# A change to a kernel

A Trainium2 kernel in raw Bass. Each change is traced through the code before it is run; then its result is given, and at the end why.

## The inputs

From the reference program:

~~~python
D_MODEL = 2048
BATCH = 1
SEQ = 256
DEPTH = 1
CHUNK = 64
EPS = 1e-6
GMLP_BLOCK = 128
GMLP_WIDTH = D_MODEL // 2
GMLP_GROUPS = 8
GMLP_GROUP_DIM = GMLP_WIDTH // GMLP_GROUPS
HEAD_DIM = 64
N_Q_HEADS = 16
N_KV_HEADS = 4
GQA_GROUP = N_Q_HEADS // N_KV_HEADS
WINDOW = 128
WINDOW_CHUNKS = WINDOW // CHUNK
Q_WIDTH = N_Q_HEADS * HEAD_DIM
KV_WIDTH = N_KV_HEADS * HEAD_DIM
N_BUCKETS = 32
MAX_DISTANCE = 128
D_FF = 4 * D_MODEL
CONV_WIDTH = 3
OFF_U = 0
OFF_V = OFF_U + GMLP_WIDTH
OFF_Q = OFF_V + GMLP_WIDTH
OFF_K = OFF_Q + Q_WIDTH
OFF_KV = OFF_K + KV_WIDTH
OFF_GA = OFF_KV + KV_WIDTH
OFF_GB = OFF_GA + D_MODEL
IN_COLS = OFF_GB + D_MODEL
kernel_name = "hybrid_gmlp_swa_sink_block"
_drawn_inputs = setup_inputs
def setup_inputs(seed: int = 0) -> dict:
    key = jax.random.key(seed)
    ks = jax.random.split(key, 20)
    f32 = jnp.float32
    nrm = lambda k, shp, sc: jax.random.normal(k, shp, f32) * sc
    return {
        "x": nrm(ks[0], (BATCH, SEQ, D_MODEL), 1.0),
        "ln_pre_mix": 1.0 + nrm(ks[1], (D_MODEL,), 0.05),
        "w_in": nrm(ks[2], (D_MODEL, IN_COLS), D_MODEL ** -0.5),
        "ln_v_g": 1.0 + nrm(ks[3], (GMLP_WIDTH,), 0.05),
        "ln_v_b": nrm(ks[4], (GMLP_WIDTH,), 0.02),
        "w_spatial": nrm(ks[5], (GMLP_GROUPS, GMLP_BLOCK, GMLP_BLOCK), GMLP_BLOCK ** -0.5),
        "b_spatial": 1.0 + nrm(ks[6], (GMLP_GROUPS, GMLP_BLOCK), 0.1),
        "rel_bias": nrm(ks[7], (N_BUCKETS, N_Q_HEADS), 0.2),
        "sinks": nrm(ks[8], (N_Q_HEADS,), 0.5),
        "w_a_out": nrm(ks[9], (GMLP_WIDTH, D_MODEL), GMLP_WIDTH ** -0.5),
        "w_b_out": nrm(ks[10], (Q_WIDTH, D_MODEL), Q_WIDTH ** -0.5),
        "w_o": nrm(ks[11], (D_MODEL, D_MODEL), D_MODEL ** -0.5),
        "ln_post_mix": 1.0 + nrm(ks[12], (D_MODEL,), 0.05),
        "ln_pre_ffn": 1.0 + nrm(ks[13], (D_MODEL,), 0.05),
        "w_up": nrm(ks[14], (D_MODEL, 2 * D_FF), D_MODEL ** -0.5),
        "conv_w": nrm(ks[15], (CONV_WIDTH, 2 * D_FF), CONV_WIDTH ** -0.5),
        "w_down": nrm(ks[16], (D_FF, D_MODEL), D_FF ** -0.5),
        "ln_post_ffn": 1.0 + nrm(ks[17], (D_MODEL,), 0.05),
    }
def setup_inputs(seed=0):
    import zlib
    import numpy as np
    out = dict(_drawn_inputs(seed))
    spreads = {}
    factors = {'ln_v_b': 5.617, 'sinks': 8.0}
    for name, (base, spread) in spreads.items():
        noise = np.random.default_rng([zlib.crc32(name.encode()), seed]).standard_normal(out[name].shape)
        drawn = base * np.exp(spread * noise) if base else spread * noise
        out[name] = __import__('jax').numpy.asarray(drawn.astype(out[name].dtype))
    for name, factor in factors.items():
        out[name] = (out[name] * factor).astype(out[name].dtype)
    return out
~~~

## The kernel

This version passes the check below. Parts that the changes do not touch are left out, as marked.

~~~python
import math
from contextlib import ExitStack
import concourse.bass as bass
from concourse import mybir
ALU = mybir.AluOpType
ACT = mybir.ActivationFunctionType
AX = mybir.AxisListType
F32 = mybir.dt.float32
F32R = mybir.dt.float32r
P = 128
S = 256
T = S // P
D = 2048
KD = D // P
# ... lines 15 to 17 left out
HD = 64
HQ = 16
HKV = 4
REP = HQ // HKV
QW = HQ * HD
KVW = HKV * HD
BUCKETS = 32
FF = 4 * D
EPS = 1e-6
OFF_V = GW
OFF_Q = 2 * GW
OFF_GA = OFF_Q + QW + 2 * KVW
REL = 192
UNIT = 2048
HALF = UNIT // 2
RAW = 4
RING = 4
GC = 256
# ... lines 36 to 43 stand in the diff
N_GATE = N_U + 2 * 2 * GW // GC
N_Y = N_GATE + 2 * 2 * 2 * D // GC
N_WO = N_Y + 2 * 2 * D // GC
N_UP = N_WO + 2 * KD
N_DOWN = N_UP + 2 * 2 * 2 * FF // GC
N_END = N_DOWN + 2 * FF // P
G_QKV = 0
G_U = G_QKV + (QW + 2 * KVW) // GC
G_GATE = G_U + GW // GC
G_Y = G_GATE + 2 * D // GC
G_UP = G_Y + 2 * D // GC
G_END = G_UP + 2 * FF // GC
XPIECES = ((0, 1), (1, 2), (2, 3), (3, 4), (4, 6), (6, 8), (8, 16))
def block_program(nc, x, x_t, pre_gains, w_in, ln_v_g, ln_v_b, w_spatial, b_spatial, rel_bias, sinks, w_a_out, w_b_out,
                  w_o, ln_post_mix, w_up, conv_w, w_down, ln_post_ffn, bucket_onehot, out):
    x = x.rearrange("b s d -> (b s) d")
    out = out.rearrange("b s d -> (b s) d")
    bias_rows = nc.dram_tensor("bias_rows", (CHUNK, HQ * REL), F32, kind="Internal").ap()
# ... lines 62 to 65 left out
    with ExitStack() as ctx:
        def sb(name, shape, dt=F32):
            return ctx.enter_context(nc.sbuf_tensor(name, shape, dt))
        def sem(name):
            return ctx.enter_context(nc.semaphore(name))
        raw = sb("raw", [P, RAW, UNIT])
        w_hi = sb("w_hi", [P, RING, HALF], F32R)
        w_lo_padded = sb("w_lo", [P, RING, HALF + P], F32R)
        w_lo = w_lo_padded[:, :, 0:HALF]
        w_lo_shifted = [w_lo_padded[:, slot, 2:2 + HALF] for slot in range(RING)]
        actT = sb("actT", [P, KD, 2, S], F32R)
        xs = sb("xs", [P, 2, RING, S], F32R)
# ... lines 78 to 140 left out
        forms = actT[:].rearrange("p k a s -> p (k a s)")
        B1, B2, BT, BLK = 0, 512, 1536, 512
        b_hi, b_lo = forms[:, 0:7 * BLK], forms[:, 7 * BLK:14 * BLK]
        s_hi, s_lo = forms[:, 7168:7680], forms[:, 7680:8192]
        a_hi, a_lo = a_parts[:, 0, :], a_parts[:, 1, :]
        pair_hi, pair_lo = b_hi[:, 0:2 * BLK], b_lo[:, 0:2 * BLK]
        b22_parts = ((b_hi[:, 2 * BLK:BT], b_lo[:, 2 * BLK:BT]), (forms[:, 14 * BLK:15 * BLK], forms[:, 15 * BLK:16 * BLK]))
# ... lines 148 to 157 left out
        def two(v):
            return v.rearrange("p (b c) -> p b c", b=2)
        def quarters(block):
            return block.rearrange("p (a b c) -> p a b c", a=2, b=2)
# ... lines 162 to 168 left out
        raw_landed = [sem(f"raw_landed{i}") for i in range(RAW)]
# ... lines 170 to 182 left out
        hi_ready = sem("hi_ready")
        lo_ready = sem("lo_ready")
        half_used = sem("half_used")
        copied = sem("copied")
        summed = sem("summed")
# ... lines 188 to 238 left out
        form_summed = sem("form_summed")
        form_hi = sem("form_hi")
        form_lo = sem("form_lo")
# ... lines 242 to 254 left out
        x_lo_landed = [sem(f"x_lo_landed{i}") for i in range(RING // 2)]
# ... lines 256 to 259 left out
        LAST_SQ, LAST_SUM = (22, 23), (24, 25)
# ... lines 261 to 267 left out
        SUMS, HALVES_HI = 7, 5
        class Sweep:
            def __init__(self, index, start, units, sevens, src, sums, s123, s4, p_bank, behind=None, block_sums=None):
                self.index, self.start, self.units, self.sevens = index, start, units, sevens
                self.src, self.sums, self.s123, self.s4, self.p_bank = src, sums, s123, s4, p_bank
                self.stored = FIRST[0] if index == 1 else 0
                self.block_sums = sums if block_sums is None else block_sums
                self.place = behind.place + 2 * (behind.units - len(behind.sevens)) if behind else 0
                self.ring_start = behind.ring_start if behind else start
                self.middle = range(sevens[0], sevens[-1] + 1)
                self.left = range(sevens[-1] + 1, units)
                self.done = (behind.done if behind else []) + [start + 2 * u + j + 1 for u in range(units)
                                                               if u not in sevens for j in range(2)]
                self.sevens_done = start + 2 * sevens[-1] + 2
        WO_SEVENS = (3, 5)
        wo_sweep = Sweep(0, N_WO, KD // 2, WO_SEVENS, gates, wo_sums, wo_s123, wo_s4, 0)
        down0 = Sweep(1, N_DOWN, FF // P // 2, DOWN_SEVENS[0], ffT, yn[0], None, None, 0)
        down1 = Sweep(2, N_DOWN + FF // P, FF // P // 2, DOWN_SEVENS[1], ffT, yn[1], None, None, 4, behind=down0, block_sums=sums1)
        FORMS = (0, len(WO_SEVENS), len(WO_SEVENS) + len(DOWN_SEVENS[0]))
        class Unit:
            def __init__(self, sweep, u):
                self.sweep = sweep
                self.k = 2 * u
                self.before = sweep.start + 2 * u
                self.slot = u % RAW
                self.landed = 16 * (self.before // 2 // RAW + 1)
                sevens = [x for x in sweep.sevens if x < u]
                self.forms = FORMS[sweep.index] + len(sevens)
                self.place = sweep.place + 2 * (u - len(sevens))
                self.freed = sweep.start + 2 * (sevens[-1] + 1 if sevens else 0)
                self.seven = u in sweep.sevens
                self.first = u == sweep.sevens[0]
                self.last = u == sweep.sevens[-1]
                self.early_sums = self.first or self.seven and u - 2 not in sweep.sevens
            def free_at(self, j):
                place = self.place + j
                return self.sweep.done[place - RING] if place >= RING else self.sweep.ring_start + place - RING + 1
        WO_SUMS, WO_HALVES, DOWN_SUMS, DOWN_HI, DOWN_LO = SUMS * FORMS[1], HALVES_HI * FORMS[1], 3, 4, 3
        class DownUnit(Unit):
# ... lines 307 to 312 stand in the diff
                used = [w.start + 2 * v + 2 for w in (down0, down1) for v in w.sevens]
                self.part_free = used[n - 2] if n > 1 else N_DOWN
                self.last_seven_done = used[n - 1] if n else N_DOWN
                self.pair = self.place % RING // 2
                before = [Unit(w, v) for w in (down0, down1)[:sweep.index] for v in range(w.stored, STORED)
                          if v not in w.sevens and (w is not sweep or v < u)]
                self.x_lo_at = 16 * (1 + sum(v.place % RING // 2 == self.pair for v in before))
        CONV = 6
        YS = 3
        def head_at(i):
            return i // REP * REP + i % 2 * 2 + i % REP // 2
        def att_base(kv, n):
            return kv * sum(ATT) + n * ATT[0]
        block = ctx.enter_context(nc.Block())
        @block.sync
        def _(sp):
            def load(m, slot, src):
                if not (isinstance(m, int) and m == 0):
                    sp.wait_ge(lo_ready, 8 * m + (2 * slot - 6))
                dst = raw[:, slot, :].rearrange("p (k c) -> p k c", k=src.shape[1])
                sp.dma_start(dst, src).then_inc(raw_landed[slot], 16)
# ... lines 334 to 343 left out
            for c in range(2):
                sp.dma_start(raw[:, 0, c * 512:(c + 1) * 512], w_in[:, 0, OFF_V + c * 512:OFF_V + (c + 1) * 512])\
                  .then_inc(first_half_landed[c], 16)
            load_x(1)
            for c, landed in enumerate((second_half_landed, raw_landed[0])):
                sp.dma_start(raw[:, 0, HALF + c * 512:HALF + (c + 1) * 512],
                             w_in[:, 1, OFF_V + c * 512:OFF_V + (c + 1) * 512]).then_inc(landed, 16)
            for k, landed in ((2, third_half_landed), (3, raw_landed[1])):
                load_x(k)
                sp.dma_start(raw[:, 1, k % 2 * HALF:(k % 2 + 1) * HALF], w_in[:, k, OFF_V:OFF_V + SW]).then_inc(landed, 16)
# ... lines 354 to 380 left out
            for s in range(RAW):
                sp.wait_ge(lo_ready, N_UP + 2 * s - 6)
                both = w_up[:, 4 * s:4 * s + 4, :].rearrange("p k (g c) -> p g k c", g=2)[:, :, :, 0:GC]
                sp.dma_start(raw[:, s, :].rearrange("p (g k c) -> p g k c", g=2, k=4), both).then_inc(raw_landed[s], 16)
# ... lines 385 to 395 left out
            def load_token_forms(unit):
                parts = token_forms[unit.k // 2, :, :]
                if unit.seven:
                    if unit.part_landed > 16:
                        sp.wait_ge(half_used, unit.part_free)
                    sp.dma_start(s_parts[:, unit.part, :].bitcast(F32), parts[:, P:12 * P]).then_inc(s_parts_landed[unit.part], 16)
# ... lines 402 to 405 left out
            for sweep in (down0, down1):
                for u in range(sweep.units):
                    unit = DownUnit(sweep, u)
                    sp.wait_ge(lo_ready, unit.before - 6)
                    sp.dma_start(raw[:, unit.slot, :].rearrange("p (k c) -> p k c", k=2),
                                 w_down[:, unit.k:unit.k + 2, (sweep.index - 1) * SW:sweep.index * SW])\
                      .then_inc(raw_landed[unit.slot], 16)
# ... lines 413 to 418 left out
            sp.wait_ge(lo_ready, down1.sevens_done)
# ... lines 420 to 442 left out
        def _(act):
            def split(m, h, fresh=False, free=None):
                if fresh and h == 2:
                    act.wait_ge(third_half_landed, 16)
                else:
                    act.wait_ge(raw_landed[h // 2], 16 * m + 16)
                if not fresh:
                    act.wait_ge(half_used, 8 * m + (h - RING + 1 if free is None else free))
                act.activation(w_hi[:, h % RING, :], raw[:, h // 2, h % 2 * HALF:(h % 2 + 1) * HALF], ACT.Copy)\
                   .then_inc(hi_ready, 1)
            def split_xs(m, h, src, free=None):
                act.wait_ge(half_used, 8 * m + (h - RING + 1 if free is None else free))
                act.activation(xs[:, 0, h % RING, :], src, ACT.Copy)
                split(m, h, free=free)
            def copy_out(g, bank, used):
                act.wait_ge(half_used, used)
                if not (isinstance(g, int) and g == 0):
                    act.wait_ge(summed, g)
# ... lines 461 to 466 left out
            def split_rows(which, before, quarter):
                for k in range(4 * quarter, 4 * quarter + 4):
                    act.wait_ge(tr_done, before + k + 1)
                    act.activation(actT[:, k, 0, :], ps[:, 4 + k % 4, 0:S], ACT.Copy, scale=gvec[:, which, k:k + 1])\
                       .then_inc(hi_split, 1)
            def split_early(m, h):
                act.wait_ge(raw_landed[h // 2], 16 * m + 16)
                act.activation(early_hi[h], raw[:, h // 2, h % 2 * HALF:(h % 2 + 1) * HALF], ACT.Copy).then_inc(hi_ready, 1)
            def split_first_rows(which, before, t):
                tokens = slice(t * P, (t + 1) * P)
                for k in range(4):
                    act.wait_ge(tr_done, before + 4 * t + k + 1)
# ... lines 479 to 482 left out
            def root(col, t, before):
                act.wait_ge(ms_done, before + t + 1)
# ... lines 485 to 491 left out
            for c, ready in enumerate((first_columns_ready, hi_ready)):
                act.wait_ge(first_half_landed[c], 16)
                act.activation(w_hi[:, 0, c * 512:(c + 1) * 512], raw[:, 0, c * 512:(c + 1) * 512], ACT.Copy).then_inc(ready, 1)
            for c, (landed, ready) in enumerate(((second_half_landed, first_columns_ready), (raw_landed[0], hi_ready))):
                act.wait_ge(landed, 16)
# ... lines 497 to 620 left out
            def y_turn(i, first=False):
                m = i + N_Y // 8
                g = 4 * i + G_Y
                for h in range(8):
# ... lines 625 to 642 left out
                    if h == (4 if first else 3):
                        if first:
                            act.wait_ge(scaled, G_Y)
                        for off in (0, KD):
                            part = gates[:, bass.ds(4 * i + off, 4), :]
                            act.activation(part, part, ACT.Sigmoid).then_inc(sig_done, 1)
# ... lines 649 to 655 left out
            def round_given(unit):
                block = raw[:, unit.slot, :]
                act.wait_ge(raw_landed[unit.slot], unit.landed)
                act.wait_ge(half_used, unit.freed)
                act.activation(b_hi[:, B2:BT], block[:, 2 * BLK:4 * BLK], ACT.Copy).then_inc(form_hi, 1)
                act.activation(b_hi[:, B1:B2], block[:, 0:BLK], ACT.Copy).then_inc(form_hi, 1)
                act.activation(a_hi, given(unit), ACT.Copy).then_inc(form_hi, 1)
            def round_sums(unit):
                n = SUMS * unit.forms
                sums = unit.sweep.sums
                act.wait_ge(form_summed, n + 2)
                act.activation(b_hi[:, BT:BT + 2 * BLK], sums[:, 0, :], ACT.Copy).then_inc(form_hi, 1)
                act.wait_ge(form_summed, n + 6)
                act.activation(s_hi[:, 0:3 * P], unit.sweep.s123, ACT.Copy)
                act.activation(s_hi[:, 3 * P:4 * P], unit.sweep.s4, ACT.Copy).then_inc(form_hi, 1)
                act.wait_ge(form_summed, n + 7)
                act.activation(b_hi[:, BT + 2 * BLK:BT + 4 * BLK], sums[:, 1, :], ACT.Copy).then_inc(hi_ready, 2)
            def b_half(unit, j):
                slot = (unit.place + j) % RING
                act.wait_ge(half_used, unit.free_at(j))
# ... lines 676 to 687 stand in the diff
            def round_block_sums(unit):
                sums = unit.sweep.block_sums
                act.wait_ge(form_summed, unit.summed + 1)
                if unit.turn:
                    act.wait_ge(middle_products_done, unit.turn)
                act.activation(b_hi[:, BT:BT + 2 * BLK], sums[:, 0, :], ACT.Copy).then_inc(form_hi, 1)
                act.wait_ge(form_summed, unit.summed + 3)
                act.wait_ge(half_used, unit.last_seven_done)
                act.activation(b_hi[:, BT + 2 * BLK:BT + 4 * BLK], sums[:, 1, :], ACT.Copy).then_inc(hi_ready, 2)
            def middle(sweep, behind_first=None):
                for u in sweep.middle:
                    unit = Unit(sweep, u) if sweep is wo_sweep else DownUnit(sweep, u)
                    if unit.seven and sweep is wo_sweep:
# ... lines 701 to 712 stand in the diff
                act.activation(sweep.sums[:, 1, 0:BLK], ps[:, sweep.p_bank, :], ACT.Copy).then_inc(u_copied, 1)
            act.wait_ge(br_lo, 4)
            for t in range(T):
                act.dma_start(x2[:, t, :], x[t * P:(t + 1) * P, :]).then_inc(x2_landed[t], 16)
            act.dma_start(gain, ln_post_mix.partition_broadcast(P)).then_inc(small["gain"], 16)
            for h in range(2 * WO_SEVENS[0]):
                b_half(Unit(wo_sweep, h // 2), h % 2)
                if h == 1:
                    copy_out(G_UP - 2, 0, N_WO - 2)
                if h == 3:
                    copy_out(G_UP - 1, 2, N_WO)
            act.wait_ge(y_step, YS * D // GC)
            middle(wo_sweep)
            for h in range(wo_sweep.left[0] * 2, KD):
                if h == KD - 1:
                    copy_p1(wo_sweep)
                b_half(Unit(wo_sweep, h // 2), h % 2)
            for i in range(2):
# ... lines 731 to 780 left out
            def up_turn(it, forms=True, first_forms=False):
                m = it + N_UP // 8
                for h in range(8):
                    split(m, h)
                    if forms and h == 2:
# ... lines 786 to 838 left out
        def _(dve):
            def split(m, h, shifted=True):
                dve.wait_ge(hi_ready, 8 * m + (h + 1))
                lo = w_lo_shifted[h % RING] if shifted else w_lo[:, h % RING, :]
                dve.tensor_tensor(lo, raw[:, h // 2, h % 2 * HALF:(h % 2 + 1) * HALF],
                                  w_hi[:, h % RING, :].bitcast(F32), ALU.subtract).then_inc(lo_ready, 1)
            def split_xs(m, h, src):
                dve.wait_ge(hi_ready, 8 * m + (h + 1))
                dve.tensor_tensor(xs[:, 1, h % RING, :], src, xs[:, 0, h % RING, :].bitcast(F32), ALU.subtract)
                split(m, h, shifted=False)
            def add_out(g, bank, dst):
                dve.wait_ge(copied, g + 1)
                dve.tensor_tensor(dst, ps[:, bank:bank + 2, 0:S], lo_part, ALU.add).then_inc(summed, 1)
            def add_scaled(g, bank, dst):
                add_out(g, bank, dst)
                dve.wait_ge(summed, g + 1)
# ... lines 855 to 859 left out
            def recip(col, t, before):
                dve.wait_ge(rt_done, before + t + 1)
                dve.reciprocal(stat[:, RECIP + col + t:RECIP + col + t + 1], stat[:, ROOT + col + t:ROOT + col + t + 1])\
                   .then_inc(rs_done, 1)
                dve.wait_ge(rs_done, before + t + 1)
            def split_x(k):
# ... lines 866 to 869 left out
                dve.scalar_tensor_tensor(out=actT[:, k, 1, :], in0=xT[:, k, :], scalar=gvec[:, 0, k:k + 1],
                                         in1=actT[:, k, 0, :].bitcast(F32), op0=ALU.mult,
                                         op1=ALU.subtract).then_inc(lo_split, 1)
            def split_rows(which, before, quarter):
                for k in range(4 * quarter, 4 * quarter + 4):
                    dve.wait_ge(hi_split, before + k + 1)
                    dve.scalar_tensor_tensor(out=actT[:, k, 1, :], in0=ps[:, 4 + k % 4, 0:S],
                                             scalar=gvec[:, which, k:k + 1], in1=actT[:, k, 0, :].bitcast(F32),
                                             op0=ALU.mult, op1=ALU.subtract).then_inc(lo_split, 1)
            def split_early(m, h):
                dve.wait_ge(hi_ready, 8 * m + (h + 1))
                dve.tensor_tensor(early_lo[h], raw[:, h // 2, h % 2 * HALF:(h % 2 + 1) * HALF],
                                  early_hi[h].bitcast(F32), ALU.subtract).then_inc(lo_ready, 1)
            def split_first_rows(which, before, t):
                tokens = slice(t * P, (t + 1) * P)
                for k in range(4):
                    dve.wait_ge(hi_split, before + 4 * t + k + 1)
                    dve.scalar_tensor_tensor(out=actT[:, k, 1, tokens], in0=ps[:, 4 + k, tokens],
                                             scalar=gvec[:, which, k:k + 1], in1=actT[:, k, 0, tokens].bitcast(F32),
                                             op0=ALU.mult, op1=ALU.subtract).then_inc(lo_split, 1)
# ... lines 890 to 992 left out
            def gate_turn(kv, n, first=False):
# ... lines 994 to 1028 left out
                dve.tensor_tensor(sc, sc, spread(TOP), ALU.subtract).then_inc(att, 1)
                dve.tensor_tensor(soft[:, SHIFT, :], sink[:, heads], soft[:, TOP, :], ALU.subtract).then_inc(att, 1)
# ... lines 1031 to 1057 left out
            def branch(g, bank, c, which, is_out=False):
                done = YS * c
                if which == 0:
                    if not is_out:
                        add_out(g, bank, ysum)
                    dve.wait_ge(summed, g + 1)
                    dve.tensor_tensor(yprod, ysum, gates[:, bass.ds(2 * c, 2), :], ALU.mult).then_inc(y_step, 1)
                else:
                    dve.wait_ge(y_step, done + 1)
                    add_out(g, bank, ysum)
                    dve.wait_ge(summed, g + 1)
# ... lines 1069 to 1103 left out
            def sweep_out(bank, t, dst, gains, ready, count):
                dve.wait_ge(ready, count)
                dve.tensor_tensor(two(dst), ps[:, bank + 2 * t:bank + 2 * t + 2, :], two(gains), ALU.mult)\
                   .then_inc(sw_out, 1)
            def sum_forms(unit, done):
                n = SUMS * unit.forms
                sweep = unit.sweep
                block = raw[:, unit.slot, :]
                t13, t2, t4 = two(sweep.sums[:, 0, :]), sweep.sums[:, 1, 0:BLK], sweep.sums[:, 1, BLK:2 * BLK]
                b21, b22 = block[:, 2 * BLK:3 * BLK], block[:, 3 * BLK:4 * BLK]
# ... lines 1114 to 1116 left out
                dve.wait_ge(lo_ready, done)
                dve.wait_ge(raw_landed[unit.slot], unit.landed)
                dve.tensor_tensor(s1, a21, a22, ALU.add).then_inc(form_summed, 1)
                dve.tensor_tensor(t13, quarters(block)[:, :, 1, :], quarters(block)[:, 0, :, :], ALU.subtract).then_inc(form_summed, 1)
                dve.wait_ge(form_summed, n + 1)
                dve.tensor_tensor(s2, s1, a11, ALU.subtract).then_inc(form_summed, 1)
                dve.tensor_tensor(s3, a11, a21, ALU.subtract).then_inc(form_summed, 1)
                dve.wait_ge(form_summed, n + 2)
                dve.tensor_tensor(t2, b22, sweep.sums[:, 0, 0:BLK], ALU.subtract).then_inc(form_summed, 1)
                dve.wait_ge(form_summed, n + 3)
                dve.tensor_tensor(sweep.s4, a12, s2, ALU.subtract).then_inc(form_summed, 1)
                dve.wait_ge(form_summed, n + 5)
                dve.tensor_tensor(t4, b21, t2, ALU.subtract).then_inc(form_summed, 1)
            def sum_blocks(unit, done):
                sums = unit.sweep.block_sums
                block = raw[:, unit.slot, :]
                t2, t4 = sums[:, 1, 0:BLK], sums[:, 1, BLK:2 * BLK]
                b21, b22 = block[:, 2 * BLK:3 * BLK], block[:, 3 * BLK:4 * BLK]
                dve.wait_ge(lo_ready, done)
                dve.wait_ge(raw_landed[unit.slot], unit.landed)
                dve.tensor_tensor(two(sums[:, 0, :]), quarters(block)[:, :, 1, :], quarters(block)[:, 0, :, :], ALU.subtract)\
                   .then_inc(form_summed, 1)
                dve.wait_ge(form_summed, unit.summed + 1)
                dve.tensor_tensor(t2, b22, sums[:, 0, 0:BLK], ALU.subtract).then_inc(form_summed, 1)
                dve.wait_ge(form_summed, unit.summed + 2)
                dve.tensor_tensor(t4, b21, t2, ALU.subtract).then_inc(form_summed, 1)
            def rest(lo, full, hi):
                return dve.tensor_tensor(lo, full, hi.bitcast(F32), ALU.subtract)
            def rest_of_given(unit):
                n = HALVES_HI * unit.forms
                dve.wait_ge(form_hi, n + 1)
                rest(b_lo[:, B2:BT], raw[:, unit.slot, 2 * BLK:4 * BLK], b_hi[:, B2:BT]).then_inc(form_lo, 1)
                dve.wait_ge(form_hi, n + 2)
                rest(b_lo[:, B1:B2], raw[:, unit.slot, 0:BLK], b_hi[:, B1:B2]).then_inc(form_lo, 1)
                dve.wait_ge(form_hi, n + 3)
                rest(a_lo, given(unit), a_hi).then_inc(form_lo, 1)
            def rest_of_sums(unit):
                n = HALVES_HI * unit.forms
                sweep = unit.sweep
                dve.wait_ge(form_hi, n + 4)
                rest(b_lo[:, BT:BT + 2 * BLK], sweep.sums[:, 0, :], b_hi[:, BT:BT + 2 * BLK]).then_inc(form_lo, 1)
                dve.wait_ge(form_hi, n + 5)
                rest(s_lo[:, 0:3 * P], sweep.s123, s_hi[:, 0:3 * P])
                rest(s_lo[:, 3 * P:4 * P], sweep.s4, s_hi[:, 3 * P:4 * P]).then_inc(form_lo, 1)
# ... lines 1161 to 1193 stand in the diff
                rest(xs[:, 1, slot, :], unit.sweep.src[:, unit.k + j, :], xs[:, 0, slot, :])
                rest(w_lo[:, slot, :], raw[:, unit.slot, j * HALF:(j + 1) * HALF], w_hi[:, slot, :]).then_inc(lo_ready, 1)
            def middle(sweep):
                for u in sweep.middle:
                    unit, after = Unit(sweep, u), Unit(sweep, u + 1)
                    if unit.seven:
                        if not unit.early_sums:
                            sum_forms(unit, unit.before)
                        rest_of_given(unit)
                        rest_of_sums(unit)
                    else:
                        if after.early_sums:
                            sum_forms(after, unit.before)
                        b_half(unit, 0)
                        b_half(unit, 1)
            def sum_products(sweep):
                u, n = sweep.sums, 4 * sweep.index
                p5, p6, p7 = (ps[:, sweep.p_bank + q, :] for q in (1, 2, 3))
                dve.wait_ge(u_copied, sweep.index + 1)
                dve.tensor_tensor(u[:, 1, BLK:SW], p6, u[:, 1, 0:BLK], ALU.add).then_inc(u_summed, 1)
                dve.wait_ge(u_summed, n + 1)
                dve.tensor_tensor(u[:, 0, 0:BLK], p7, u[:, 1, BLK:SW], ALU.add).then_inc(u_summed, 1)
                dve.tensor_tensor(u[:, 1, BLK:SW], p5, u[:, 1, BLK:SW], ALU.add).then_inc(u_summed, 1)
                dve.wait_ge(u_summed, n + 2)
                dve.tensor_tensor(u[:, 0, BLK:SW], p5, u[:, 0, 0:BLK], ALU.add).then_inc(u_summed, 1)
            def add_sums(sweep, used):
                dve.wait_ge(half_used, used)
                dve.wait_ge(u_summed, 4 * sweep.index + 4)
                for t in range(T):
                    part = two(sweep.sums[:, t, :])
                    dve.tensor_tensor(part, ps[:, 4 + 2 * t:6 + 2 * t, :], part, ALU.add).then_inc(c_summed, 1)
            for h in range(2 * WO_SEVENS[0]):
                unit = Unit(wo_sweep, h // 2)
                if h == 2 * WO_SEVENS[0] - 1:
                    sum_forms(Unit(wo_sweep, WO_SEVENS[0]), unit.before + 1)
                b_half(unit, h % 2)
# ... lines 1230 to 1234 left out
            middle(wo_sweep)
            for h in range(wo_sweep.left[0] * 2, KD):
                if h == KD - 1:
                    sum_products(wo_sweep)
                b_half(Unit(wo_sweep, h // 2), h % 2)
            for i in range(2):
                m = N_WO // 8 + 2 + i
                for h in range(8):
                    split_xs(m, h, gates[:, 8 * i + h, :])
                    if i == 0 and h == 3:
                        add_sums(wo_sweep, 8 * m)
# ... lines 1246 to 1251 left out
            def residual(piece, t, parts=1):
# ... lines 1253 to 1258 left out
                for c0 in range(piece * XC, (piece + 1) * XC, width):
                    part = x1[:, t, c0:c0 + width]
                    dve.scalar_tensor_tensor(out=part, in0=part,
# ... lines 1262 to 1267 left out
            def first_columns_mean(sweep_col, i, sq_count, tot_count):
                dve.wait_ge(sq_done, sq_count)
                part = stat[:, LAST_SUM[i]:LAST_SUM[i] + 1]
                dve.tensor_tensor(part, stat[:, sweep_col + 1:sweep_col + 2], stat[:, sweep_col + T + 1:sweep_col + T + 2],
                                  ALU.add).then_inc(tot_done, 1)
                dve.wait_ge(tot_done, tot_count)
                dve.tensor_scalar(part, part, 1.0 / D, EPS, ALU.mult, ALU.add).then_inc(tot_done, 1)
# ... lines 1275 to 1318 left out
            def conv(g, local, it, src, dst, tile0):
                done = CONV * local
                dve.wait_ge(summed, g + 1)
# ... lines 1322 to 1358 left out
            def sum_tokens(it):
# ... lines 1360 to 1366 left out
                dve.tensor_tensor(s3, a11, a21, ALU.subtract).then_inc(tokens_summed, 1)
                dve.wait_ge(tokens_summed, 4 * it - 7)
                dve.tensor_tensor(s2, s1, a11, ALU.subtract).then_inc(tokens_summed, 1)
                dve.wait_ge(tokens_summed, 4 * it - 5)
                dve.tensor_tensor(s4, a12, s2, ALU.subtract).then_inc(tokens_summed, 1)
            def rest_of_tokens(it):
                dve.wait_ge(tokens_hi, 2 * it - 2)
                dve.tensor_tensor(st_x_lo, ffT[:, bass.ds(2 * it - 4, 2), :], st_x_hi.bitcast(F32), ALU.subtract)
                dve.tensor_tensor(st_s_lo, token_sums[:], st_s_hi.bitcast(F32), ALU.subtract).then_inc(tokens_lo, 1)
# ... lines 1376 to 1394 left out
            def rest_of_u():
                for t in range(T):
                    dve.wait_ge(u_rounded, t + 1)
                    dve.tensor_tensor(u_lo[:, t * SW:(t + 1) * SW], yn[1][:, t, :],
                                      u_hi[:, t * SW:(t + 1) * SW].bitcast(F32), ALU.subtract).then_inc(u_rest, 1)
# ... lines 1400 to 1434 left out
            def result(t, sweep, outs, c0=0, c1=SW):
                dve.wait_ge(sw_out, outs)
                part = x1[:, t, sweep * SW + c0:sweep * SW + c1]
# ... lines 1438 to 1456 left out
        def _(pe):
# ... lines 1458 to 1463 left out
            def half_a(m, h, k0, bank, rows_before):
                early = h < EARLY
                hi, lo = (early_hi[h], early_lo[h]) if early else (w_hi[:, h % RING, :], w_lo[:, h % RING, :])
                pe.wait_ge(hi_ready, 8 * m + (h + 1))
# ... lines 1468 to 1472 left out
                pe.wait_ge(lo_ready, 8 * m + (h + 1))
# ... lines 1474 to 1478 left out
            def wide_of_tile(m, h, t, columns, bank, rows_before):
                tokens = slice(t * P, (t + 1) * P)
                pe.wait_ge(hi_ready, 8 * m + (h + 1))
# ... lines 1482 to 1491 left out
            def narrow_early(m, h, columns, bank):
                pe.wait_ge(lo_ready, 8 * m + (h + 1))
# ... lines 1494 to 1498 left out
            def pair_a(m, h0, k0, k_first, k_last, bank, lo_first=False, branch_lo=False, wide_next=False):
                def run_hi(signal):
                    for h in (h0, h0 + 1):
                        pe.wait_ge(hi_ready, 8 * m + (h + 1))
# ... lines 1503 to 1511 left out
                def run_lo(signal):
                    for h in (h0, h0 + 1):
                        pe.wait_ge(lo_ready, 8 * m + (h + 1))
# ... lines 1515 to 1531 left out
            def half_b(ready, slot, bank, first, last):
                x_hi, x_lo = xs[:, 0, slot, :], xs[:, 1, slot, :]
                pe.wait_ge(lo_ready, ready)
# ... lines 1535 to 1543 left out
            def last_halves(m, between=None, products=None):
                def tile(t, h, columns):
                    tokens = slice(t * P, (t + 1) * P)
                    slot = h % RING
# ... lines 1548 to 1552 left out
                for h in range(4, 8):
                    if products and h == 7:
                        products()
                    pe.wait_ge(lo_ready, 8 * m + (h + 1))
# ... lines 1557 to 1565 left out
            def half_v(k):
                slot = k % RING
# ... lines 1568 to 1571 left out
                else:
                    pe.wait_ge(lo_split, k + 1)
                    pe.wait_ge(hi_ready, k + 1)
                for xpart, wpart in ((x_hi, w_hi), (x_lo, w_hi), (x_hi, w_lo)):
                    if wpart is w_lo:
                        pe.wait_ge(lo_ready, k + 1)
                    elif k < 2 and xpart is x_lo:
                        pe.wait_ge(lo_split, k + 1)
                    for c in range(2):
                        if k < 2 and c == 1 and xpart is x_hi and wpart is w_hi:
                            pe.wait_ge(hi_ready, k + 1)
# ... lines 1583 to 1588 left out
            def bank_free(g):
                if not (isinstance(g, int) and g < 2):
                    pe.wait_ge(summed, g - 1)
# ... lines 1592 to 1677 left out
            for kv in range(HKV):
                for n in range(T):
                    j = 2 * kv + n
                    after = {5: lambda: gate_and_probs(kv, n)}
                    if n == 0:
                        after[1] = lambda: scores_and_values(kv)
                    elif kv == HKV - 1:
                        after[7] = lambda: values(kv)
                    group_turn(j + N_GATE // 8, 2 * j + G_GATE, after)
# ... lines 1687 to 1694 left out
            def b_turn(m, bank, halves, first=False, last=False):
                for h in halves:
                    half_b(8 * m + (h + 1), h % RING, bank, first and h == 0, last and h == 7)
            def seven_products(unit):
                p_bank, c_bank = unit.sweep.p_bank, 4 - unit.sweep.p_bank
                down = unit.sweep is not wo_sweep
                given_hi, given_lo, sums_hi, sums_lo = a_hi, a_lo, s_hi, s_lo
                if down:
                    given_hi = a_parts[:, unit.part, :]
                    parts = s_parts[:, unit.part, :]
# ... lines 1705 to 1708 left out
                    return sums_hi[:, q * P:(q + 1) * P], sums_lo[:, q * P:(q + 1) * P]
                def b(at):
                    return b_hi[:, at:at + BLK], b_lo[:, at:at + BLK]
                def together(products):
                    for x_part, y_part in ((0, 0), (0, 1), (1, 0)):
                        for x, y, bank, alone in products:
                            ins = pe.matmul(ps[:, bank, :], x[x_part], y[y_part],
                                            start=(unit.first and alone and x_part + y_part == 0),
                                            stop=(unit.last and alone and x_part == 1))
                    return ins
                p1 = (a_given(0), b(B1), p_bank, True)
                p2 = (a_given(2), b(B2), c_bank + 2, False)
                p3 = (a_sum(3), b22_parts[unit.part] if down else b(B2 + BLK), c_bank + 3, False)
                p4 = (a_given(1), b(BT + 3 * BLK), c_bank, False)
                p5 = (a_sum(0), b(BT), p_bank + 1, True)
                p6 = (a_sum(1), b(BT + 2 * BLK), p_bank + 2, True)
                p7 = (a_sum(2), b(BT + BLK), p_bank + 3, True)
                if down:
                    pe.wait_ge(form_hi, unit.hi + 3)
                    pe.wait_ge(s_parts_landed[unit.part], unit.part_landed)
                pe.wait_ge(form_lo, unit.lo + 1 if down else HALVES_HI * unit.forms + 3)
                firsts = together((p1, p2))
                if down:
                    firsts.then_inc(first_products_done, 1)
                pe.wait_ge(form_lo, unit.lo + 3 if down else HALVES_HI * unit.forms + 5)
                middles = together((p3, p5, p7))
                if down:
                    middles.then_inc(middle_products_done, 1)
                pe.wait_ge(lo_ready, unit.before + 2)
                together((p4, p6)).then_inc(half_used, 2)
            def ordinary(unit, j, first=False, last=False):
                if unit.sweep is not wo_sweep and unit.stored and j == 0:
                    pe.wait_ge(x_lo_landed[unit.pair], unit.x_lo_at)
                half_b(unit.before + j + 1, (unit.place + j) % RING, 4 - unit.sweep.p_bank, first, last)
            def middle(sweep):
                for u in sweep.middle:
                    unit = Unit(sweep, u) if sweep is wo_sweep else DownUnit(sweep, u)
                    if unit.seven:
                        seven_products(unit)
                    else:
                        ordinary(unit, 0)
                        ordinary(unit, 1)
            for h in range(2 * WO_SEVENS[0]):
                ordinary(Unit(wo_sweep, h // 2), h % 2, first=h == 0)
            pe.wait_ge(summed, G_UP)
            middle(wo_sweep)
            for h in range(wo_sweep.left[0] * 2, KD):
                ordinary(Unit(wo_sweep, h // 2), h % 2, last=h == KD - 1)
# ... lines 1757 to 1791 left out
            for place in range(2, 8):
                half_a(m, place, place // 2 * 4, place % 2 * 2, KD + 4)
                if place in (2, 4):
                    turn_rows(place // 2 + 1)
# ... lines 1796 to 1798 left out
            def add_products():
                pe.wait_ge(u_rest, T)
                for part in (u_hi, u_lo):
                    for bank in range(4):
                        pe.matmul(ps[:, bank, :], ident_r, part[:, bank * BLK:(bank + 1) * BLK], start=False, stop=False)
            for h in range(2 * FIRST[0]):
                ordinary(DownUnit(down0, h // 2), h % 2, first=h == 0)
            pe.wait_ge(summed, G_END)
            middle(down0)
            for h in range(down0.left[0] * 2, FF // P):
                ordinary(DownUnit(down0, h // 2), h % 2, last=h == FF // P - 1)
# ... lines 1810 to 1852 left out
~~~

## The check

Each version is built for the chip and then run in the instruction-level simulator with its race detector on. The run must end, and the outputs must be finite and agree with the reference within bounds. A version can fail by a data race, a semaphore race, a deadlock, NaN or inf, wrong values, a read of memory that it has not written, or a refusal by the build. The simulator fills memory that was never written with NaN and refuses most reads of bytes that still belong to an earlier tile.

## Change 1, to the kernel above

~~~diff
--- before.py
+++ after.py
@@ -36,8 +36,8 @@
 SW = 1024
 STORED = FF // GC - 2
 FIRST = (3, 2)
-DOWN_SEVENS = ((3, 5, 6, 8, 10, 11, 13, 15, 16, 18, 20, 21, 23, 25, 26, 28),
-               (2, 4, 5, 7, 9, 10, 12, 14, 15, 17, 19, 20, 22, 24, 25, 27))
+DOWN_SEVENS = ((3, 5, 6, 8, 9, 11, 13, 14, 16, 17, 19, 21, 22, 24, 25, 27, 29),
+               (2, 4, 5, 7, 8, 10, 12, 13, 15, 16, 18, 20, 21, 23, 24, 26, 28))
 N_VSG = 0
 N_QKV = N_VSG + KD
 N_U = N_QKV + 2 * 2 * (QW + 2 * KVW) // GC
@@ -307,6 +307,8 @@
             def __init__(self, sweep, u):
                 super().__init__(sweep, u)
                 self.stored = sweep.stored <= u < STORED
+                self.second = self.seven and u - 1 in sweep.sevens and u + 1 in sweep.middle and u + 1 not in sweep.sevens
+                self.behind_second = not self.seven and u in sweep.middle and u - 1 in sweep.sevens and u - 2 in sweep.sevens
                 n = self.forms - FORMS[1]
                 self.summed, self.hi, self.lo = WO_SUMS + DOWN_SUMS * n, WO_HALVES + DOWN_HI * n, WO_HALVES + DOWN_LO * n
                 self.turn, self.part, self.part_landed = n, n % 2, 16 * (n // 2 + 1)
@@ -676,12 +678,14 @@
                 act.activation(xs[:, 0, slot, :], unit.sweep.src[:, unit.k + j, :], ACT.Copy)
                 act.wait_ge(raw_landed[unit.slot], unit.landed)
                 act.activation(w_hi[:, slot, :], raw[:, unit.slot, j * HALF:(j + 1) * HALF], ACT.Copy).then_inc(hi_ready, 1)
-            def round_given_blocks(unit):
+            def round_given_blocks(unit, between=None):
                 block = raw[:, unit.slot, :]
                 act.wait_ge(raw_landed[unit.slot], unit.landed)
                 act.wait_ge(half_used, unit.part_free)
                 act.activation(b22_parts[unit.part][0], block[:, 3 * BLK:4 * BLK], ACT.Copy).then_inc(form_hi, 1)
                 act.activation(a_parts[:, unit.part, :], given(unit), ACT.Copy).then_inc(form_hi, 1)
+                if between:
+                    between()
                 if unit.turn:
                     act.wait_ge(first_products_done, unit.turn)
                 act.activation(two(pair_hi), quarters(block)[:, :, 0, :], ACT.Copy).then_inc(form_hi, 1)
@@ -701,12 +705,14 @@
                         round_given(unit)
                         round_sums(unit)
                     elif unit.seven:
-                        round_given_blocks(unit)
+                        after = DownUnit(sweep, u + 1)
+                        round_given_blocks(unit, between=(lambda: b_half(after, 0)) if unit.second else None)
                         round_block_sums(unit)
                         if unit.first and behind_first:
                             behind_first()
                     else:
-                        b_half(unit, 0)
+                        if sweep is wo_sweep or not unit.behind_second:
+                            b_half(unit, 0)
                         b_half(unit, 1)
             def copy_p1(sweep):
                 act.wait_ge(half_used, sweep.sevens_done)
@@ -1161,33 +1167,72 @@
                 dve.wait_ge(hi_ready, unit.before + 2)
                 rest(b_lo[:, BT + 2 * BLK:BT + 4 * BLK], sweep.sums[:, 1, :], b_hi[:, BT + 2 * BLK:BT + 4 * BLK])\
                     .then_inc(lo_ready, 2)
-            def rest_of_given_blocks(unit):
-                block = raw[:, unit.slot, :]
-                dve.wait_ge(form_hi, unit.hi + 3)
-                rest(two(pair_lo), quarters(block)[:, :, 0, :], two(pair_hi)).then_inc(form_lo, 1)
-                rest(b22_parts[unit.part][1], block[:, 3 * BLK:4 * BLK], b22_parts[unit.part][0]).then_inc(form_lo, 1)
-            def rest_of_block_sums(unit):
-                sums = unit.sweep.block_sums
-                dve.wait_ge(form_hi, unit.hi + 4)
-                rest(b_lo[:, BT:BT + 2 * BLK], sums[:, 0, :], b_hi[:, BT:BT + 2 * BLK]).then_inc(form_lo, 1)
-                dve.wait_ge(hi_ready, unit.before + 2)
-                rest(b_lo[:, BT + 2 * BLK:BT + 4 * BLK], sums[:, 1, :], b_hi[:, BT + 2 * BLK:BT + 4 * BLK])\
-                    .then_inc(lo_ready, 2)
+            def stored_half(unit, j):
+                slot = (unit.place + j) % RING
+                dve.wait_ge(hi_ready, unit.before + j + 1)
+                rest(w_lo[:, slot, :], raw[:, unit.slot, j * HALF:(j + 1) * HALF], w_hi[:, slot, :]).then_inc(lo_ready, 1)
             def stored_unit(unit):
                 for j in range(2):
-                    slot = (unit.place + j) % RING
-                    dve.wait_ge(hi_ready, unit.before + j + 1)
-                    rest(w_lo[:, slot, :], raw[:, unit.slot, j * HALF:(j + 1) * HALF], w_hi[:, slot, :]).then_inc(lo_ready, 1)
+                    stored_half(unit, j)
+            def half_behind_second(unit, seven):
+                slot = unit.place % RING
+                dve.wait_ge(hi_ready, seven.before + 1)
+                rest(w_lo[:, slot, :], raw[:, unit.slot, 0:HALF], w_hi[:, slot, :]).then_inc(lo_ready, 1)
+            def block_differences(unit, previous):
+                block = raw[:, unit.slot, :]
+                dve.wait_ge(form_lo, previous.lo + 3)
+                dve.wait_ge(raw_landed[unit.slot], unit.landed)
+                dve.tensor_tensor(two(unit.sweep.block_sums[:, 0, :]), quarters(block)[:, :, 1, :], quarters(block)[:, 0, :, :],
+                                  ALU.subtract).then_inc(form_summed, 1)
+            def second_difference(unit, previous):
+                sums = unit.sweep.block_sums
+                dve.wait_ge(form_summed, unit.summed + 1)
+                dve.wait_ge(lo_ready, previous.before + 2 + previous.second)
+                dve.tensor_tensor(sums[:, 1, 0:BLK], raw[:, unit.slot, 3 * BLK:4 * BLK], sums[:, 0, 0:BLK], ALU.subtract)\
+                   .then_inc(form_summed, 1)
+            def rest_of_second_block(unit):
+                dve.wait_ge(form_hi, unit.hi + 1)
+                rest(b22_parts[unit.part][1], raw[:, unit.slot, 3 * BLK:4 * BLK], b22_parts[unit.part][0]).then_inc(form_lo, 1)
+            def last_difference(unit):
+                sums = unit.sweep.block_sums
+                dve.wait_ge(form_summed, unit.summed + 2)
+                dve.tensor_tensor(sums[:, 1, BLK:2 * BLK], raw[:, unit.slot, 2 * BLK:3 * BLK], sums[:, 1, 0:BLK], ALU.subtract)\
+                   .then_inc(form_summed, 1)
+            def rest_of_pair(unit):
+                dve.wait_ge(form_hi, unit.hi + 3)
+                rest(two(pair_lo), quarters(raw[:, unit.slot, :])[:, :, 0, :], two(pair_hi)).then_inc(form_lo, 1)
+            def rest_of_first_sums(unit):
+                dve.wait_ge(form_hi, unit.hi + 4)
+                rest(b_lo[:, BT:BT + 2 * BLK], unit.sweep.block_sums[:, 0, :], b_hi[:, BT:BT + 2 * BLK]).then_inc(form_lo, 1)
+            def rest_of_second_sums(unit):
+                dve.wait_ge(hi_ready, unit.before + 2)
+                rest(b_lo[:, BT + 2 * BLK:BT + 4 * BLK], unit.sweep.block_sums[:, 1, :], b_hi[:, BT + 2 * BLK:BT + 4 * BLK])\
+                    .then_inc(lo_ready, 2)
             def down_middle(sweep):
+                previous = None
                 for u in sweep.middle:
-                    unit = DownUnit(sweep, u)
-                    if not unit.seven:
-                        stored_unit(unit)
+                    unit, after = DownUnit(sweep, u), DownUnit(sweep, u + 1)
+                    if unit.seven:
+                        if unit.first:
+                            rest_of_second_block(unit)
+                        else:
+                            second_difference(unit, previous)
+                            rest_of_second_block(unit)
+                            last_difference(unit)
+                        rest_of_pair(unit)
+                        rest_of_first_sums(unit)
+                        if after.seven:
+                            block_differences(after, unit)
+                        if unit.second:
+                            half_behind_second(after, unit)
+                        rest_of_second_sums(unit)
+                        previous = unit
                     else:
-                        if not unit.first:
-                            sum_blocks(unit, unit.before)
-                        rest_of_given_blocks(unit)
-                        rest_of_block_sums(unit)
+                        if not unit.behind_second:
+                            stored_half(unit, 0)
+                        if after.seven:
+                            block_differences(after, previous)
+                        stored_half(unit, 1)
             def b_half(unit, j):
                 slot = (unit.place + j) % RING
                 dve.wait_ge(hi_ready, unit.before + j + 1)
~~~

### Trace

1. The hunks in order:
 - `DOWN_SEVENS`: 17 units per sweep instead of 16, with new indices.
 - `DownUnit`: new flags `second` and `behind_second`.
 - ACT `round_given_blocks`: a `between` callback after the `a_parts` rounding and before `pair_hi`.
 - ACT `middle`: half 0 of the unit behind a second seven is rounded inside that seven, touching `xs`, `w_hi` and `hi_ready`.
 - DVE: the work of the three block helpers in `down_middle` is split into single operations on `block_sums`, `b22_parts`, `pair_lo` and `b_lo`, with `form_summed`, `form_lo` and `lo_ready`. `down_middle` is reordered around them.
 - PE: no hunk.

2. Flags, sweep down0. Sevens 8 and 9 are adjacent and 10 is ordinary inside the middle 3..29, so unit 9 has `second` true and unit 10 has `behind_second` true. Unit 3 (next is 4, previous is 2) has neither. Unit 29 is last and `u - 1` = 28 is not a seven, so it is not second. In down1, units 4 and 5 give 5 second and 6 behind. No triple of sevens exists, so each behind unit has exactly one second seven before it.

3. Does moving half 0 break the `hi_ready` count? Take seven 9 with `before` = b. ACT adds 1 for half 0 of unit 10 (b+1), then 2 in `round_block_sums` (b+3), then 1 for half 1 (b+4). DVE `half_behind_second` waits for `seven.before + 1`, met exactly by the half. `rest_of_second_sums` waits for b+2, which is reached only by the step to b+3. `stored_half(unit 10, 1)` waits for `before + 2` = b+4. All hold.

4. And `lo_ready`? DVE adds 1 (b+1), 2 (b+3), then 1 (b+4). PE for seven 9 waits for b+2, reached only at b+3. `ordinary(unit 10, 0)` waits for `unit.before + 1` = b+3, by which time half 0 is complete. SP reloads a raw slot at `unit.before - 6`, two above the `before` of the unit four back: b+2 for seven 9 and b+4 for unit 10. Both come after the last DVE read of that block. The counting closes.

5. Can ACT deadlock in the early half? It waits for `half_used` at `free_at(0)`, the completion of the place four earlier. That is an ordinary half ahead of sevens 8 and 9, so its value is at most that of seven 8's `before`. PE reaches it without anything from seven 9. The raw load of unit 10 needs `lo_ready` at b-4. No cycle shows in the printed lines; lines 402 to 418 of SP are partly left out.

6. Place arithmetic: 32 - 17 = 15 ordinary units give 30 places, so down1 starts at place 30, slot 2. `slot`, `pair`, `free_at` and `x_lo_at` are all derived from place, and place stays even, so halves 0 and 1 stay in one pair. Part alternation goes by `n % 2`, with `part_free` from the `used` list. Sevens stop at 29, below `STORED` = 30. Nothing printed holds a literal 16.

7. `form_summed`: each later seven gets `block_differences` (+1), `second_difference` (+2), `last_difference` (+3), equal to `DOWN_SUMS` = 3. The first seven skips all three, as the old `if not unit.first` did. The overwrite of `sums[:, 0, :]` follows `form_lo` at `previous.lo + 3`, and that rest itself waited for ACT's `form_hi` at hi+4. The overwrite of `sums[:, 1, 0:BLK]` follows `lo_ready` at previous.before + 2, or + 3 behind a second. That agrees with step 4.

8. What does each `form_lo` value mean now? In the old code `rest_of_given_blocks` wrote `pair_lo` first, giving lo+1, then `b22_parts[unit.part][1]`, giving lo+2; then `rest_of_block_sums` wrote the first sums, giving lo+3. In the new `down_middle`, `rest_of_second_block(unit)` runs before `rest_of_pair(unit)` for first and later sevens alike. So lo+1 now means b22's rest, lo+2 means `pair_lo`, and lo+3 means the first sums. The total still equals `DOWN_LO` = 3.

9. Who consumes lo+1? PE `seven_products`: `pe.wait_ge(form_lo, unit.lo + 1 if down else ...)`, then `firsts = together((p1, p2))`. With `p1` on `b(B1)` and `p2` on `b(B2)`, where B1 = 0, B2 = 512 and BLK = 512, the low operands are `b_lo[:, 0:512]` and `b_lo[:, 512:1024]`. That is exactly `pair_lo = b_lo[:, 0:2 * BLK]`. The pass (0, 1) multiplies by these bytes.

10. Does another PE wait cover `pair_lo`? `pe.wait_ge(form_hi, unit.hi + 3)` covers ACT's `pair_hi` only, and `rest_of_pair` waits for the same value, so PE and DVE are released by one event. `s_parts_landed` concerns DMA. The next wait, lo+3, comes after `firsts` is issued. For unit 3 of down0 with lo = L: ACT raises hi+1 for b22, DVE raises L+1, ACT reaches hi+3, and then DVE writes `b_lo[:, 0:1024]` while PE streams from it. Nothing orders the two.

11. Could earlier waits on the queue order them? Before the first seven, PE waits for `lo_ready` of ordinary halves, and DVE signals those before it starts `rest_of_pair`. For later sevens PE's earlier waits refer to the previous seven. The Trainium skill's overview page says engines run in parallel and synchronise only through semaphores, so queue position on DVE gives PE nothing. The read is unordered in every one of the 34 down sevens.

12. The opposite side: `pair_hi` is overwritten only after `first_products_done` at `unit.turn`, and `pair_lo` follows `form_hi` at hi+3, so old reads are protected. p3 uses b22's low part behind lo+3, which still covers it. The fault is confined to p1 and p2.

13. Weighing: counts balance, so no hang is expected from the printed lines. The bytes of `b_lo` hold earlier finite data, so wrong sums would be only a consequence of timing. The first certain fault is PE reading `pair_lo` against DVE writing it, at the first seven of down0. The forecast is that the race detector reports a data race in SBUF.

Verdict before the run: it fails with a data race (chance of passing: 3 in 100).

### Result

The version failed with a data race.

~~~text
RaceCondition: Single-core race (core 0)
READ(actT) without proper synchronization with prior op WRITE(actT) which is DVE instruction #1523, but this READ is only synchronized with DVE instructions through #1522.
Prior Instruction I-3914 : DVE TensorTensor wait:S[form_hi]>=13 out=[dt.float32r@actT_set+3584:[[8192, 128], [1, 1024]]] in=[dt.float32@raw_set+6144:[[8192, 128], [1024, 2], [1, 512]], dt.float32@actT_set:[[8192, 128], [1, 1024]]] op=AluOpType.subtract  update:S[form_lo]++1
Current Instruction I-8194 :  PE Matmult out=[dt.float32@ps_set:[[4096, 128], [1, 512]]] in=[dt.float32r@actT_set+3584:[[8192, 128], [1, 512]], dt.float32r@a_parts_set:[[768, 128], [1, 128]]] start_tensor_calc=False stop_tensor_calc=False tile_size=(128, 128) tile_position=(0, 0) 
~~~

## Trying a fix

Steps 8 to 10 found this. DVE #1523 (I-3914) is `rest_of_pair`: `form_hi` 13 is WO_HALVES + 3. PE I-8194 reads its 3584 span through `form_lo` at `unit.lo + 1`, now #1522, `rest_of_second_block`. The wait must count the pair: `unit.lo + 2`.

~~~diff
--- before.py
+++ after.py
@@ -1772,5 +1772,5 @@
                     pe.wait_ge(form_hi, unit.hi + 3)
                     pe.wait_ge(s_parts_landed[unit.part], unit.part_landed)
-                pe.wait_ge(form_lo, unit.lo + 1 if down else HALVES_HI * unit.forms + 3)
+                pe.wait_ge(form_lo, unit.lo + 2 if down else HALVES_HI * unit.forms + 3)
                 firsts = together((p1, p2))
                 if down:
~~~

At `unit.lo + 2` both the b22 rest and `pair_lo` are written, so p1 and p2 read finished bytes in all 34 down sevens, while the new DVE order stays. No count changes. `rest_of_pair` needs only ACT's hi+3, whose wait on `first_products_done` names the previous turn, so no cycle appears. The wait at lo+3 still covers p3, p5 and p7. The remaining risk is a second fault in the early half or in the left-out SP lines. Chance of passing: 90 in 100.

The patched version passed the check.

The run confirms that waiting for `unit.lo + 2` removes the race and that no second fault lay behind it in the simulator; the patched version was not run on a chip. This is a cure and gives up nothing of the change. In the forecast, "needs only ACT's hi+3" is too narrow: `rest_of_pair` also queues behind DVE's waits on `raw_landed` and `form_summed`. By the same count, calling `rest_of_pair` before `rest_of_second_block` would also mend it (not run).

## Why change 1 failed

The deciding rule, from the message and the code, is that the reading engine must be synchronized with the writing engine through the instruction that writes the bytes; here the wait on `form_lo` must reach the count raised by that instruction. Before the change `rest_of_given_blocks` wrote `pair_lo` first, so `unit.lo + 1` was enough. A chip would be harmed too: the Trainium skill's architecture page calls unsynchronised access to the same memory a real hazard. PE could multiply stale or half-written low parts (not run).

The trace in hindsight. Steps 8 to 10 decided it, and the failure came at the first down seven, as step 13 forecast.

Step 6, "Nothing printed holds a literal 16", is false: `16 * (n // 2 + 1)` and others do, and so does `HQ = 16`, though none of them counts the sevens. In the same step, "derived from place" holds for the local `slot` of the ring; the attribute `unit.slot` is `u % RAW`. Step 12, "`pair_hi` is overwritten only after `first_products_done`", is false for the first down seven, where `unit.turn` is 0 and that wait is skipped; no earlier down product exists there. Step 11, "For later sevens PE's earlier waits refer to the previous seven", is false where an ordinary unit stands between: before seven 5 of down0, PE last waits for `lo_ready` of unit 4's halves. DVE raises those counts before it starts `rest_of_pair` too, so the conclusion stands. Step 10, "covers ACT's `pair_hi` only", is too narrow: `unit.hi + 3` also counts ACT's roundings into `b22_parts` and `a_parts`. It does not count `pair_lo`, which is what the step needs.

Step 5 admitted left-out SP lines. The patched version keeps the early half and the new seven counts and passed, which settles the doubts about deadlock and counts in the simulator.

To carry over. When a change reorders two operations that raise the same counting semaphore, work out again which write each count announces, and check every wait on it, on any engine, even if the total stays the same.
